# A change to a kernel

A Trainium2 kernel in raw Bass. Each change is traced through the code before it is run; then its result is given, and at the end why.

## The inputs

From the reference program:

~~~python
D_MODEL = 1024
BATCH = 1
SEQ = 256
DEPTH = 1
DEC_BATCH = 1
DEC_SEQ = 1024
PAST_LEN = 256
GRID_W = 64
N_HEADS = 8
HEAD_DIM = 64
V_DIM = 2 * HEAD_DIM
ATTN_WIDTH = N_HEADS * V_DIM
D_HYENA = D_MODEL // 2
HYENA_ORDER = 2
FILTER_EMB = 33
FILTER_HIDDEN = 64
D_FF = 4 * D_MODEL
ROPE_THETA = 10000.0
EPS = 1e-6
Q_BLOCK = 128
DECAY_TARGET = 1e-2
FAST_DECAY_PCT = 0.3
SLOW_DECAY_PCT = 1.5
Q_COLS = N_HEADS * 2 * HEAD_DIM
K_COLS = N_HEADS * 2 * HEAD_DIM
V_COLS = N_HEADS * V_DIM
HY_COLS = 3 * D_HYENA
GATE_COLS = 2 * D_MODEL
IN_COLS = Q_COLS + K_COLS + V_COLS + HY_COLS + GATE_COLS
SPLITS = (Q_COLS, Q_COLS + K_COLS, Q_COLS + K_COLS + V_COLS, Q_COLS + K_COLS + V_COLS + HY_COLS)
kernel_name = "diff_hyena_prefix_dit_step"
~~~

The reference program's inputs, by name, type and shape:

~~~text
x_prompt: float32 [1, 256, 1024]
x_sample: float32 [1, 1024, 1024]
cache_k: float32 [1, 1, 256, 8, 2, 64]
cache_v: float32 [1, 1, 256, 8, 128]
c: float32 [1, 1024]
c_ctx: float32 [1024]
w_ada: float32 [1, 1024, 6144]
b_ada: float32 [1, 6144]
norm1_g: float32 [1, 1024]
norm2_g: float32 [1, 1024]
w_in: float32 [1, 1024, 6656]
lam_q1: float32 [1, 64]
lam_k1: float32 [1, 64]
lam_q2: float32 [1, 64]
lam_k2: float32 [1, 64]
attn_subln_g: float32 [1, 128]
conv_w: float32 [1, 3, 1536]
conv_b: float32 [1, 1536]
filt_w1: float32 [1, 33, 64]
filt_b1: float32 [1, 64]
filt_w2: float32 [1, 64, 64]
filt_b2: float32 [1, 64]
filt_w3: float32 [1, 64, 2048]
filt_freq: float32 [1, 64]
hy_bias: float32 [1, 2, 512]
w_br_attn: float32 [1, 1024, 1024]
w_br_hy: float32 [1, 512, 1024]
w_out: float32 [1, 1024, 1024]
w_up: float32 [1, 1024, 4096]
w_down: float32 [1, 4096, 1024]
final_g: float32 [1024]
~~~

## The kernel

This version passes the check below. Parts that the changes do not touch are left out, as marked.

~~~python
from contextlib import ExitStack, contextmanager
import math
import numpy as np
import concourse.bass as bass
from concourse import mybir
F32 = mybir.dt.float32
F32R = mybir.dt.float32r
ALU = mybir.AluOpType
ACT = mybir.ActivationFunctionType
AX = mybir.AxisListType
P = 128
D = 1024
KD = D // P
CTX, LAT, PAST = 256, 1024, 256
T = CTX + LAT
TT = T // P
SEGS = [(0, CTX), (CTX, LAT)]
# ... lines 18 to 20 left out
HEADS, HD, VD = 8, 64, 128
# ... lines 22 to 33 left out
class Room:
    def __init__(self, nc, name, ctx):
        self.nc, self.name, self.ctx, self.sems = nc, name, ctx, []
    def sb(self, name, shape, dt=F32):
        return self.ctx.enter_context(self.nc.sbuf_tensor(f"{self.name}_{name}", shape, dt))
    def bank(self, name):
        return self.ctx.enter_context(self.nc.psum_tensor(f"{self.name}_{name}", [P, 512], F32))
    def sem(self, name):
        self.sems.append(self.nc.alloc_semaphore(name=f"{self.name}_{name}"))
        return self.sems[-1]
# ... lines 44 to 53 left out
def stage_consts(nc, g):
    LAM_INIT = 0.8 - 0.6 * math.exp(0.0)
    with stage(nc, "cst") as st:
        loaded, cleared, made, sig, done, lam_mm, lam_e = (
            st.sem(n) for n in ("loaded", "cleared", "made", "sig", "done", "lam_mm", "lam_e"))
# ... lines 59 to 91 left out
        def _(dve):
# ... lines 93 to 98 left out
            step(dve.tensor_tensor(g.silu[:], sg[:], raw[:], ALU.mult))
            step(dve.tensor_scalar(g.subln[:], g.subln[:], 1.0 - LAM_INIT, None, ALU.mult))
            dve.wait_ge(lam_mm, 1)
            step(dve.tensor_copy(lam_b[:], bank[:, 0:2 * HD]))
            step(dve.tensor_tensor(lam_p[:].rearrange("p a d -> p (a d)"), lam_b[:], bank[:, 2 * HD:4 * HD], ALU.mult))
            step(dve.tensor_reduce(lam_s[:], lam_p[:], AX.X, ALU.add))
            dve.wait_ge(lam_e, 1)
            step(dve.scalar_tensor_tensor(out=g.neg_lam[:], in0=lam_x[:, 1:2], scalar=-LAM_INIT, in1=lam_x[:, 0:1],
                                          op0=ALU.add, op1=ALU.subtract))
def stage_norm1(nc, g, h_hi, h_lo):
    with stage(nc, "n1") as st:
# ... lines 110 to 115 left out
        w_in, w_used, x_in, mod_mm, mod_done, ab_done = (
            st.sem(n) for n in ("w_in", "w_used", "x_in", "mod_mm", "mod_done", "ab_done"))
        w_ins = [w_in, st.sem("w_in1")]
# ... lines 119 to 138 left out
        def _(dve):
            dve.wait_ge(w_used, FIRST_ADA // NW)
            for s in range(2):
                m = dve.tensor_tensor(g.mod[:, 0:FIRST_ADA, s], pm[:, :, s], g.bada[:, 0:FIRST_ADA], ALU.add)
            m.then_inc(mod_done, 1)
            dve.wait_ge(mod_done, 1)
            for s in range(2):
                m = dve.scalar_tensor_tensor(out=ab[:, 0, :, s], in0=g.mod[:, KD:2 * KD, s], scalar=1.0,
                                             in1=g.n1[:], op0=ALU.add, op1=ALU.mult)
# ... lines 148 to 160 left out
def norm_buffers(st):
# ... lines 162 to 172 left out
    (b.squared, b.summed, b.token_sums, b.var_done, b.std_done, b.rstd_done, b.diag_done, b.spread, b.xn_done,
     b.hf_done, b.hi_done, b.lo_done) = (
        st.sem(n) for n in ("squared", "summed", "token_sums", "var_done", "std_done", "rstd_done", "diag_done",
# ... lines 176 to 184 left out
def norm_sum_dve(dve, g, b):
    for k in range(KD):
# ... lines 187 to 189 left out
        else:
            dve.wait_ge(b.summed, k)
            dve.tensor_tensor(b.acc[:], b.acc[:], b.sq[:, k % 2], ALU.add).then_inc(b.summed, 1)
    dve.wait_ge(b.token_sums, 1)
    dve.tensor_scalar(b.var[:], b.p_sum[:], 1.0 / D, EPS, ALU.mult, ALU.add).then_inc(b.var_done, 1)
# ... lines 195 to 197 left out
    for t in range(TT):
        m = dve.tensor_scalar(b.diag[:, t], g.ident[:], b.rstd[:, t:t + 1], None, ALU.mult)
# ... lines 200 to 203 left out
        mm = pe.matmul(b.p_sum[:, t:t + 1], b.acc[:, t * P:(t + 1) * P], g.ones[:, 0:1], start=True, stop=True)
    mm.then_inc(b.token_sums, 1)
    pe.wait_ge(b.diag_done, 1)
    for c, (at, n) in enumerate(CHUNKS):
# ... lines 208 to 211 left out
def norm_apply_dve(dve, x, b, affine):
    dve.wait_ge(b.spread, 1)
    for k in range(KD):
        if k >= 2:
            dve.wait_ge(b.lo_done, k - 1)
        for c, (at, n) in enumerate(CHUNKS):
            m = dve.tensor_tensor(b.xn[:, k % 2, at:at + n], x[:, k, at:at + n], b.p_r[c][:, 0:n], ALU.mult)
        m.then_inc(b.xn_done, 1)
        dve.wait_ge(b.xn_done, k + 1)
        for s, (at, n) in enumerate(SEGS):
            a, sh = affine(k, s)
            m = dve.tensor_scalar(b.hf[:, k % 2, at:at + n], b.xn[:, k % 2, at:at + n], a, sh, ALU.mult,
                                  ALU.add)
        m.then_inc(b.hf_done, 1)
def split_hi_act(act, b, hi):
    for k in range(KD):
        act.wait_ge(b.hf_done, k + 1)
        act.activation(hi[:, k, :], b.hf[:, k % 2], ACT.Copy).then_inc(b.hi_done, 1)
def split_lo_pool(pool, b, hi, lo):
    for k in range(KD):
        pool.wait_ge(b.hi_done, k + 1)
        pool.tensor_tensor(lo[:, k, :], b.hf[:, k % 2], hi[:, k, :], ALU.subtract).then_inc(b.lo_done, 1)
    pool.wait_ge(b.lo_done, KD)
def products(pe, out, w_hi, w_lo, x_hi, x_lo, first, last):
    pe.matmul(out, w_hi, x_hi, start=first, stop=False)
    pe.matmul(out, w_hi, x_lo, start=False, stop=False)
    return pe.matmul(out, w_lo, x_hi, start=False, stop=last)
def stage_project(nc, g, h_hi, h_lo):
# ... lines 240 to 242 left out
    with stage(nc, "prj") as st:
# ... lines 244 to 251 left out
        raw_in = [st.sem(f"raw_in{s}") for s in range(2)]
        wa_in = [st.sem(f"wa_in{s}") for s in range(2)]
        stored = [st.sem(f"stored{s}") for s in range(2)]
        hi_done, lo_done, chunk_mm, evac, ada_mm, ada_out, fin = (
            st.sem(n) for n in ("hi_done", "lo_done", "chunk_mm", "evac", "ada_mm", "ada_out", "fin"))
# ... lines 257 to 287 left out
        def _(act):
            def split(i, s):
                act.wait_ge(raw_in[s], 16 * i + 16)
                act.activation(w_hi[s][:], raw[s][:], ACT.Copy).then_inc(hi_done, 1)
            for s in range(2):
                split(0, s)
            with act.Fori(1, N // 2) as i:
                for s in range(2):
                    act.wait_ge(chunk_mm, (2 * i + s - 1) * NC)
                    split(i, s)
        @block.gpsimd
        def _(pool):
            with pool.Fori(0, N // 2) as i:
                for s in range(2):
                    pool.wait_ge(hi_done, 2 * i + s + 1)
                    pool.tensor_tensor(w_lo[s][:], raw[s][:], w_hi[s][:], ALU.subtract).then_inc(lo_done, 1)
# ... lines 304 to 328 left out
        def _(dve):
# ... lines 330 to 346 left out
            for s in range(2):
                m = dve.tensor_tensor(g.mod[:, FIRST_ADA:ADA_U, s], mod2[:, :, s], g.bada[:, FIRST_ADA:ADA_U],
                                      ALU.add)
            m.then_inc(fin, 1)
            dve.wait_ge(fin, 1)
def stage_values(nc, g, h_hi, h_lo):
    NB = D // 512
    with stage(nc, "val") as st:
# ... lines 355 to 359 left out
        raw_in = [st.sem(f"raw_in{j}") for j in range(2)]
        stored = [st.sem(f"stored{s}") for s in range(4)]
        hi_done, lo_done, mm_done, evac = (st.sem(n) for n in ("hi_done", "lo_done", "mm_done", "evac"))
# ... lines 363 to 381 left out
        def _(act):
            for n in range(NB):
                if n:
                    act.wait_ge(mm_done, n * TT)
                for j in range(2):
                    act.wait_ge(raw_in[j], 16 * (n + 1))
                    act.activation(w_hi[:, j * 4:j * 4 + 4, :], raw[j][:], ACT.Copy).then_inc(hi_done, 1)
        @block.gpsimd
        def _(pool):
            for n in range(NB * 2):
                pool.wait_ge(hi_done, n + 1)
                j = n % 2
                pool.tensor_tensor(w_lo[:, j * 4:j * 4 + 4, :], raw[j][:], w_hi[:, j * 4:j * 4 + 4, :],
                                   ALU.subtract).then_inc(lo_done, 1)
# ... lines 396 to 409 left out
        @block.vector
        def _(dve):
            for o in range(NB * TT):
                dve.wait_ge(mm_done, o + 1)
                if o >= 4:
                    dve.wait_ge(stored[o % 4], 16 * (o // 4))
                dve.tensor_copy(ob[o % 4][:], bank[o % 4][:]).then_inc(evac, 1)
CTX_Q, LAT_Q = CTX // P, LAT // P
UNITS = CTX_Q + LAT_Q
KEYS = CTX + PAST + LAT
PAIR = 2 * UNITS
TBLOCKS = 4
def unit_keys(u):
    return (0, CTX) if u % UNITS < CTX_Q else (CTX, PAST + LAT)
def key_chunks(n):
    return [(at, min(512, n - at)) for at in range(0, n, 512)]
def block_groups(u):
    nb = unit_keys(u)[1] // P
    return [(at, min(TBLOCKS, nb - at)) for at in range(0, nb, TBLOCKS)]
GROUPS_BEFORE, A_BEFORE, B_BEFORE = [0], [0], [0]
for _u in range(PAIR):
    _n = len(block_groups(_u))
    GROUPS_BEFORE.append(GROUPS_BEFORE[-1] + _n)
    B_BEFORE.append(B_BEFORE[-1] + _n // 2)
    A_BEFORE.append(A_BEFORE[-1] + _n - _n // 2)
PAIR_GROUPS, PAIR_A, PAIR_B = GROUPS_BEFORE[PAIR], A_BEFORE[PAIR], B_BEFORE[PAIR]
SPLIT_AT = 6
def stage_attention(nc, g, o_all, l0_all):
    with stage(nc, "att") as st:
        q_cos, q_sin = st.sb("qcos", [P, T]), st.sb("qsin", [P, LAT])
        k_cos, k_sin = st.sb("kcos", [P, LAT]), st.sb("ksin", [P, LAT])
        q_raw = [st.sb(f"qraw{s}", [P, T]) for s in range(2)]
        q_swp = [st.sb(f"qswp{s}", [P, LAT]) for s in range(2)]
        k_raw = [st.sb(f"kraw{s}", [P, KEYS]) for s in range(2)]
        k_swp = [st.sb(f"kswp{s}", [P, LAT]) for s in range(2)]
        v = [st.sb(f"v{s}", [P, KEYS // P, VD]) for s in range(2)]
        q_hi, q_lo = ([st.sb(f"q{x}{s}", [P, T], F32R) for s in range(2)] for x in ("hi", "lo"))
# ... lines 447 to 453 stand in the diff
        bank_a, bank_b = st.bank("turn_a"), st.bank("turn_b")
        tables_in, q_in, k_in, v_in = st.sem("tables_in"), *([st.sem(f"{n}_in{s}") for s in range(2)] for n in "qkv")
        prep, rotated, ready, split = (st.sem(n) for n in ("prep", "rotated", "ready", "split"))
        qk = [st.sem(f"qk{m}") for m in range(2)]
        maxed = [st.sem(f"maxed{m}") for m in range(2)]
# ... lines 459 to 468 stand in the diff
                sp.dma_start(q_raw[s][:], g.projT[h]).then_inc(q_in[s], 16)
                sp.dma_start(k_raw[s][:, 0:CTX], g.projT[h + HEADS, :, 0:CTX]).then_inc(k_in[s], 16)
                sp.dma_start(k_raw[s][:, CTX:CTX + PAST], g.d["cache_kT"][h]).then_inc(k_in[s], 16)
                sp.dma_start(k_raw[s][:, CTX + PAST:], g.projT[h + HEADS, :, CTX:]).then_inc(k_in[s], 16)
                for b in range(4):
                    dst, src = slice(32 * b, 32 * b + 32), slice(32 * (b ^ 1), 32 * (b ^ 1) + 32)
                    sp.dma_start(q_swp[s][dst], g.projT[h, src, CTX:]).then_inc(q_in[s], 16)
                    sp.dma_start(k_swp[s][dst], g.projT[h + HEADS, src, CTX:]).then_inc(k_in[s], 16)
            def load_v(h, s):
                sp.dma_start(v[s][:, 0:2], g.v_heads[h, :, 0:2]).then_inc(v_in[s], 16)
                sp.dma_start(v[s][:, 2:4], g.d["cache_v"][h]).then_inc(v_in[s], 16)
                sp.dma_start(v[s][:, 4:], g.v_heads[h, :, 2:]).then_inc(v_in[s], 16)
            for t, src in ((q_cos, g.d["q_cos"]), (q_sin, g.d["q_sin"]), (k_cos, g.d["k_cos"]), (k_sin, g.d["k_sin"])):
                sp.dma_start(t[:], src).then_inc(tables_in, 16)
            for s in range(2):
                load_qk(s, s)
                load_v(s, s)
            with sp.Fori(1, HEADS // 2) as i:
                for s in range(2):
                    sp.wait_ge(ready, 2 * i + s - 1)
                    load_qk(2 * i + s, s)
                    sp.wait_ge(pv, (2 * i + s - 1) * UNITS)
# ... lines 491 to 511 stand in the diff
            head(HEADS // 2 - 1, 1)
        @block.tensor
        def _(pe):
# ... lines 515 to 520 stand in the diff
                    pe.wait_ge(exped[m], i * PAIR + u)
                rows = slice(HD * m, HD * m + HD)
                for at, n in key_chunks(nk):
                    keys = slice(key0 + at, key0 + at + n)
                    mm = products(pe, scores[m][:, at:at + n], q_hi[s][rows, col:col + P], q_lo[s][rows, col:col + P],
                                  k_hi[s][rows, keys], k_lo[s][rows, keys], True, True)
                mm.then_inc(qk[m], 1)
            def turn(i, u, r, first):
                at, nb = block_groups(u)[r]
                if r == 0:
                    pe.wait_ge(combined, i * PAIR + u + 1)
                    if not first:
                        pe.wait_ge(moved_a, i * PAIR_A + A_BEFORE[u])
                elif r == 1:
                    if not first:
                        pe.wait_ge(o_out, i * PAIR + u)
                else:
                    pe.wait_ge(moved_a, i * PAIR_A + A_BEFORE[u] + 1)
                bank = bank_b if r == 1 else bank_a
                for b in range(nb):
                    mm = pe.transpose(bank[:, b * P:(b + 1) * P], a[:, (at + b) * P:(at + b + 1) * P], g.ident[:])
                mm.then_inc(turned, 1)
            def values(i, u):
                s = u // UNITS
                nb = unit_keys(u)[1] // P
                if u % UNITS == 0:
                    pe.wait_ge(v_in[s], 48 * (i + 1))
                pe.wait_ge(moved_a, i * PAIR_A + A_BEFORE[u + 1])
                if len(block_groups(u)) > 1:
                    pe.wait_ge(moved_b, i * PAIR_B + B_BEFORE[u + 1])
# ... lines 551 to 576 stand in the diff
            def exp_map(i, u, m, first):
                nk = unit_keys(u)[1]
                act.wait_ge(maxed[m], i * PAIR + u + 1)
                if not first:
                    act.wait_ge(combined, i * PAIR + u)
# ... lines 582 to 597 stand in the diff
            def output(i, u):
                act.wait_ge(pv, i * PAIR + u + 1)
                act.activation(o_all[:, bass.ds(i * PAIR + u, 1), :].rearrange("p u e -> p (u e)"), bank_b[:, 0:VD],
# ... lines 601 to 617 stand in the diff
                        split_head(i + 1, 0, False)
            split_head(0, 0, True)
            body(0, True, False)
# ... lines 621 to 628 stand in the diff
            def row_max(i, u, m, first):
                nk = unit_keys(u)[1]
                dve.wait_ge(qk[m], i * PAIR + u + 1)
                if not first:
                    dve.wait_ge(exped[m], i * PAIR + u)
                dve.tensor_reduce(nmax[:, m:m + 1], scores[m][:, 0:nk], AX.X, ALU.max, negate=True
                                  ).then_inc(maxed[m], 1)
# ... lines 636 to 644 stand in the diff
                c = i * PAIR + u
                for m in range(2):
                    dve.wait_ge(exped[m], c + 1)
                dve.reciprocal(rl1[:], l1[:]).then_inc(small, 1)
                dve.wait_ge(small, 2 * c + 1)
                dve.scalar_tensor_tensor(out=coef[:], in0=l0_all[:, bass.ds(c, 1)], scalar=rl1[:], in1=g.neg_lam[:],
                                         op0=ALU.mult, op1=ALU.mult).then_inc(small, 1)
                dve.wait_ge(small, 2 * c + 2)
                if not first:
                    dve.wait_ge(turned, i * PAIR_GROUPS + GROUPS_BEFORE[u])
                dve.scalar_tensor_tensor(out=a[:, 0:nk], in0=e[1][:, 0:nk], scalar=coef[:], in1=e[0][:, 0:nk],
# ... lines 656 to 671 stand in the diff
    N = HEADS * UNITS
    G = 2
    NG = N // G
    HG = UNITS // G
    with stage(nc, "an") as st:
        sq = st.sb("sq", [P, 2, UNITS, VD])
        ss, e2, var, std, scale = (st.sb(n, [P, N]) for n in ("ss", "e2", "var", "std", "scale"))
        oT = st.sb("oT", [P, 2, T])
        banks = [st.bank(f"t{i}") for i in range(4)]
        squared, summed, small, stdd, scaled, turned, out = (
            st.sem(n) for n in ("squared", "summed", "small", "stdd", "scaled", "turned", "out"))
        stored = [st.sem(f"stored{s}") for s in range(2)]
        block = st.block()
        @block.sync
        def _(sp):
            for h in range(HEADS):
                sp.wait_ge(out, (h + 1) * HG)
                sp.dma_start(g.oT[h], oT[:, h % 2]).then_inc(stored[h % 2], 16)
            for s in range(2):
                sp.wait_ge(stored[s], 16 * HEADS // 2)
        @block.scalar
        def _(act):
            for h in range(HEADS):
                if h >= 2:
                    act.wait_ge(summed, h - 1)
                act.activation(sq[:, h % 2], o_all[:, h * UNITS:(h + 1) * UNITS, :], ACT.Square).then_inc(squared, 1)
            act.wait_ge(small, 2)
            act.activation(std[:], var[:], ACT.Sqrt).then_inc(stdd, 1)
            for n in range(NG):
                h, u = divmod(n, HG)
                act.wait_ge(turned, n + 1)
                if h >= 2 and u == 0:
                    act.wait_ge(stored[h % 2], 16 * (h // 2))
                act.activation(oT[:, h % 2, u * G * P:(u + 1) * G * P], banks[n % 4][:, 0:G * P], ACT.Copy,
                               scale=g.subln[:]).then_inc(out, 1)
        @block.vector
        def _(dve):
            dve.tensor_tensor(e2[:], l0_all[:], l0_all[:], ALU.mult).then_inc(small, 1)
            for h in range(HEADS):
                dve.wait_ge(squared, h + 1)
                dve.tensor_reduce(ss[:, h * UNITS:(h + 1) * UNITS], sq[:, h % 2], AX.X, ALU.add).then_inc(summed, 1)
            dve.wait_ge(small, 1)
            dve.wait_ge(summed, HEADS)
            dve.scalar_tensor_tensor(out=var[:], in0=e2[:], scalar=EPS * VD, in1=ss[:], op0=ALU.mult, op1=ALU.add
# ... lines 716 to 719 left out
            for n in range(N):
                m = dve.tensor_scalar(o_all[:, n], o_all[:, n], scale[:, n:n + 1], VD ** 0.5, ALU.mult, ALU.mult)
# ... lines 722 to 732 left out
LAT_FT, CTX_FT = LAT // P, CTX // P
FTILES = LAT_FT + CTX_FT
HALF_T = [LAT // 2 // P, CTX // 2 // P]
# ... lines 736 to 752 left out
def stage_filters(nc, g):
    N = CTX + LAT
    NB = 4
    UN = filter_units()
    with stage(nc, "flt") as st:
# ... lines 758 to 777 left out
        names = ("loaded mlp_mm mlp hs w3s taps copied mixed split_hi split_lo tab_hi tab_lo spec_mm scaled fix made").split()
        loaded, mlp_mm, mlp, hs, w3s, taps, copied, mixed, split_hi, split_lo, tab_hi, tab_lo, spec_mm, scaled, fix, made = (
            st.sem(x) for x in names)
        raw_in = [st.sem(f"raw_in{s}") for s in range(2)]
        stored = [st.sem(f"stored{s}") for s in range(2)]
# ... lines 783 to 860 left out
        def _(act):
            act.wait_ge(loaded, 16 * LOADS)
            act.activation(w3_hi[:], w3[:], ACT.Copy).then_inc(w3s, 1)
# ... lines 864 to 867 left out
            act.activation(h_hi[:], h[:], ACT.Copy).then_inc(hs, 1)
            def table(m):
# ... lines 870 to 872 left out
                act.activation(t_hi[m % 2][:], raw[m % 2][:], ACT.Copy).then_inc(tab_hi, 1)
            for o in range(2):
                if o:
                    act.wait_ge(spec_mm, len(UN))
                for p in range(PAIRS):
# ... lines 878 to 881 left out
                    for i in range(2):
                        a = act.activation(cb[:, i], bank[2 * i + 1][:], ACT.Copy)
                    a.then_inc(copied, 1)
                    for i, x in enumerate(slots(p)):
                        if i == 0:
                            act.wait_ge(made, k + 1)
                        act.activation(x_hi[:, x], eo[:, i], ACT.Copy).then_inc(split_hi, 1)
# ... lines 889 to 891 left out
        def _(pool):
            pool.wait_ge(w3s, 1)
            pool.tensor_tensor(w3_lo[:], w3[:], w3_hi[:], ALU.subtract).then_inc(w3s, 1)
            pool.wait_ge(hs, 1)
            pool.tensor_tensor(h_lo[:], h[:], h_hi[:], ALU.subtract).then_inc(hs, 1)
            for o in range(2):
                for p in range(PAIRS):
                    for i, x in enumerate(slots(p)):
                        pool.wait_ge(split_hi, o * SLOTS[PAIRS] + SLOTS[p] + i + 1)
                        pool.tensor_tensor(x_lo[:, x], eo[:, i], x_hi[:, x], ALU.subtract).then_inc(split_lo, 1)
                for u in range(len(UN)):
                    m = o * len(UN) + u
                    pool.wait_ge(tab_hi, m + 1)
                    pool.tensor_tensor(t_lo[m % 2][:], raw[m % 2][:], t_hi[m % 2][:], ALU.subtract).then_inc(tab_lo, 1)
        @block.vector
        def _(dve):
            dve.wait_ge(loaded, 16 * LOADS)
            for layer in range(2):
                dve.wait_ge(mlp_mm, layer + 1)
                base = 5 * layer
                for i, (at, m) in enumerate(MLP_CH):
                    a = dve.tensor_scalar(y[:, at:at + m], bank[i][0:HID, 0:m], vec[:, layer:layer + 1], vec[:, 2:3],
                                          ALU.add, ALU.mult)
                a.then_inc(mlp, 1)
                dve.wait_ge(mlp, base + 1)
                dve.tensor_scalar(n[:], y[:], 1 / (2 * math.pi), ROUND, ALU.mult, ALU.add).then_inc(fix, 1)
                dve.wait_ge(fix, 2 * layer + 1)
                dve.tensor_scalar(n[:], n[:], -ROUND, None, ALU.add).then_inc(fix, 1)
                dve.wait_ge(fix, 2 * layer + 2)
                dve.scalar_tensor_tensor(out=y[:], in0=n[:], scalar=-TWO_PI_HI, in1=y[:], op0=ALU.mult, op1=ALU.add
                                         ).then_inc(mlp, 1)
                dve.wait_ge(mlp, base + 2)
                dve.scalar_tensor_tensor(out=y[:], in0=n[:], scalar=-TWO_PI_LO, in1=y[:], op0=ALU.mult, op1=ALU.add
# ... lines 925 to 932 left out
            def pair(o, p):
# ... lines 934 to 938 left out
                for i in range(2):
                    dve.tensor_tensor(t[:, i], bank[2 * i][:], cb[:, i], ALU.add)
                    a = dve.tensor_tensor(t[:, 2 + i], bank[2 * i][:], cb[:, i], ALU.subtract)
# ... lines 942 to 944 left out
                for i in range(2):
                    dst = t if lat else eo
                    dve.tensor_tensor(dst[:, i], t[:, i], decay[:, 2 * p + i], ALU.mult)
                    a = dve.tensor_tensor(dst[:, 2 + i], t[:, 2 + i], decay[:, 2 * p + i], ALU.mult)
                step(a)
                if lat:
                    for i in range(2):
                        dve.tensor_tensor(eo[:, 2 * i], t[:, 2 * i], t[:, 2 * i + 1], ALU.add)
                        a = dve.tensor_tensor(eo[:, 2 * i + 1], t[:, 2 * i], t[:, 2 * i + 1], ALU.subtract)
# ... lines 954 to 960 left out
            for o in range(2):
                for p in range(PAIRS):
                    pair(o, p)
                for u, (j, c) in enumerate(UN):
# ... lines 965 to 968 left out
                    dve.tensor_scalar(ob[m % 2][:], bank[4 + m % NB][:], wf[:, j:j + 1], None, ALU.mult
                                      ).then_inc(scaled, 1)
def stored_columns(mirror, tile):
    first, L, tile = (CTX, LAT, tile) if tile < HALF_T[0] else (0, CTX, tile - HALF_T[0])
    first += mirror * (L // 2)
    return slice(first + tile * P, first + (tile + 1) * P)
def folded_columns(mirror, tile):
    if not mirror:
        return stored_columns(mirror, tile)
    first, L, tile = (CTX, LAT, tile) if tile < HALF_T[0] else (0, CTX, tile - HALF_T[0])
    last = first + L - 1 - tile * P
    return slice(last, last - P if last >= P else None, -1)
def stage_short_conv(nc, g, z):
    NT = 3 * CHT
    PAD = T + 3
    with stage(nc, "sc") as st:
# ... lines 985 to 991 left out
        cached = st.sem("cached")
        cleared, w_in, mid, conv, turned, moved, x1_out = (
            st.sem(x) for x in ("cleared", "w_in", "mid", "conv", "turned", "moved", "x1_out"))
        u_in = [st.sem(f"u_in{s}") for s in range(2)]
        stored = [st.sem(f"stored{s}") for s in range(2)]
        block = st.block()
        AT = [(1, 0, CTX), (CTX + 2, CTX, LAT)]
# ... lines 999 to 1004 left out
        def _(sp):
            sp.dma_start(cw[:], g.d["conv"]).then_inc(w_in, 16)
            sp.dma_start(g.new_k, g.projT[Q_U:Q_U + K_U, :, 0:CTX]).then_inc(cached, 16)
            sp.dma_start(g.new_v, g.v[0:CTX // P]).then_inc(cached, 16)
# ... lines 1009 to 1028 left out
        def _(dve):
# ... lines 1030 to 1033 left out
            for n in range(NT):
# ... lines 1035 to 1039 left out
                for k, (col, tok, m) in enumerate(AT):
                    a = dve.tensor_scalar(acc[s][:, tok:tok + m], u[s][:, col:col + m], cw[:, n, 1:2], cw[:, n, 3:4],
                                          ALU.mult, ALU.add)
                a.then_inc(mid, 1)
                dve.wait_ge(mid, 2 * n + 1)
                for k, (col, tok, m) in enumerate(AT):
                    a = dve.scalar_tensor_tensor(out=acc[s][:, tok:tok + m], in0=u[s][:, col - 1:col - 1 + m],
                                                 scalar=cw[:, n, 0:1], in1=acc[s][:, tok:tok + m], op0=ALU.mult,
                                                 op1=ALU.add)
                a.then_inc(mid, 1)
                dve.wait_ge(mid, 2 * n + 2)
                for k, (col, tok, m) in enumerate(AT):
                    for at, to in ((0, slice(tok, tok + m // 2)),
                                   (m // 2, slice(tok + m - 1, tok + m // 2 - 1, -1))):
                        a = dve.scalar_tensor_tensor(out=dst[:, to], in0=u[s][:, col + 1 + at:col + 1 + at + m // 2],
                                                     scalar=cw[:, n, 2:3],
                                                     in1=acc[s][:, tok + at:tok + at + m // 2], op0=ALU.mult,
                                                     op1=ALU.add)
# ... lines 1058 to 1071 left out
        def _(act):
            for n, (src, mirror, tile) in enumerate(JOBS):
                act.wait_ge(turned, n + 1)
                dst = x1[:, mirror, tile] if src else z[mirror][:, tile]
                act.activation(dst, bank[n % 4][:], ACT.Copy).then_inc(moved, 1)
# ... lines 1077 to 1097 left out
def stage_hyena(nc, g, z):
    with stage(nc, "hy") as st:
# ... lines 1100 to 1112 left out
        (bias_in, runs, tab_hi, tab_lo, folded, fold_hi, fold_lo, fwd_read, g_ready, g_hi, g_lo, biased, p_copied,
         q_read, zdone, step_sem) = (st.sem(x) for x in names)
        raw_in = [st.sem(f"raw_in{s}") for s in range(2)]
        spec_in = [st.sem(f"spec_in{s}") for s in range(2)]
        gate_in = [st.sem(f"gate_in{s}") for s in range(2)]
# ... lines 1118 to 1195 left out
        def _(act):
            def table(m):
# ... lines 1198 to 1200 left out
                act.activation(t_hi[m % 2][:], raw[m % 2][:], ACT.Copy).then_inc(tab_hi, 1)
            def split_fold(n):
                act.wait_ge(folded, n + 1)
                act.activation(e_hi[:, n % HT], scr[n % 2][:, 0], ACT.Copy).then_inc(fold_hi, 1)
                act.activation(o_hi[:, n % HT], scr[n % 2][:, 1], ACT.Copy).then_inc(fold_hi, 1)
# ... lines 1206 to 1209 left out
            for o in range(2):
                for j in range(FTILES):
# ... lines 1212 to 1215 left out
                    act.activation(gc_hi[:, j], scr[n % 2][:, 0], ACT.Copy).then_inc(g_hi, 1)
                    act.activation(gs_hi[:, j], scr[n % 2][:, 2], ACT.Copy).then_inc(g_hi, 1)
                for i in range(HT):
# ... lines 1219 to 1224 left out
                    act.activation(p_sb[n % 2][:], bank[4 + 2 * (n % 2)][:], ACT.Copy).then_inc(p_copied, 1)
# ... lines 1226 to 1230 left out
        def _(pool):
            def table(m):
                pool.wait_ge(tab_hi, m + 1)
                pool.tensor_tensor(t_lo[m % 2][:], raw[m % 2][:], t_hi[m % 2][:], ALU.subtract).then_inc(tab_lo, 1)
            def split_fold(n):
                pool.wait_ge(fold_hi, 2 * n + 2)
                pool.tensor_tensor(e_lo[:, n % HT], scr[n % 2][:, 0], e_hi[:, n % HT], ALU.subtract)
                pool.tensor_tensor(o_lo[:, n % HT], scr[n % 2][:, 1], o_hi[:, n % HT], ALU.subtract
# ... lines 1239 to 1244 left out
            for o in range(2):
                for j in range(FTILES):
# ... lines 1247 to 1250 left out
                    pool.tensor_tensor(gc_lo[:, j], scr[n % 2][:, 0], gc_hi[:, j], ALU.subtract).then_inc(g_lo, 1)
                    pool.tensor_tensor(gs_lo[:, j], scr[n % 2][:, 2], gs_hi[:, j], ALU.subtract).then_inc(g_lo, 1)
                pool.wait_ge(g_lo, 2 * (o + 1) * FTILES)
                for i in range(HT):
# ... lines 1255 to 1257 left out
                    for h in range(2):
                        m = pool.tensor_tensor(scr[n % 2][:, 2 + h], z[h][:, i], bias[:, o], ALU.mult)
# ... lines 1260 to 1267 left out
        def _(dve):
# ... lines 1269 to 1273 left out
            def fold(n):
# ... lines 1275 to 1277 left out
                dve.tensor_tensor(scr[n % 2][:, 0], z[0][:, i], z[1][:, i], ALU.add)
                dve.tensor_tensor(scr[n % 2][:, 1], z[0][:, i], z[1][:, i], ALU.subtract).then_inc(folded, 1)
# ... lines 1280 to 1282 left out
            for o in range(2):
                for j in range(FTILES):
# ... lines 1285 to 1290 left out
                    dve.tensor_tensor(w[:, 0], c[:], sp_[:, 0], ALU.mult)
                    dve.tensor_tensor(w[:, 1], s[:], sp_[:, 1], ALU.mult)
                    dve.tensor_tensor(w[:, 2], s[:], sp_[:, spectra(j) - 1 if spectra(j) == SPEC else 0], ALU.mult)
                    dve.tensor_tensor(w[:, 3], c[:], sp_[:, 1], ALU.mult).then_inc(fwd_read, 1)
                    dve.wait_ge(fwd_read, n + 1)
                    dve.tensor_tensor(w[:, 0], w[:, 0], w[:, 1], ALU.subtract)
                    dve.tensor_tensor(w[:, 2], w[:, 2], w[:, 3], ALU.add).then_inc(g_ready, 1)
                for i in range(HT):
# ... lines 1299 to 1304 left out
                    dve.tensor_tensor(z[0][:, i], p_sb[n % 2][:], q[:], ALU.add)
                    dve.tensor_tensor(z[1][:, i], p_sb[n % 2][:], q[:], ALU.subtract).then_inc(q_read, 1)
                    dve.wait_ge(q_read, n + 1)
                    for h in range(2):
                        a = dve.tensor_tensor(z[h][:, i], z[h][:, i], scr[n % 2][:, 2 + h], ALU.add)
                    if o == 0:
                        step(a)
                        for h in range(2):
                            a = dve.tensor_tensor(z[h][:, i], z[h][:, i], gate[i % 2][:, h], ALU.mult)
# ... lines 1314 to 1317 left out
def stage_hyena_out(nc, g, z):
    JOBS = [(m, tile) for m in range(2) for tile in range(HT)]
    with stage(nc, "ho") as st:
# ... lines 1321 to 1323 left out
        x_in, turned, gated, stored = (st.sem(x) for x in ("x_in", "turned", "gated", "stored"))
# ... lines 1325 to 1340 left out
        def _(dve):
            dve.wait_ge(x_in, 16)
            for n, (m, tile) in enumerate(JOBS):
                dve.wait_ge(turned, n + 1)
                cols = folded_columns(m, tile)
                dve.tensor_tensor(o[:, :, cols], bank[n % 4][:].rearrange("p (c t) -> p c t", c=CHT),
                                  x2[:, :, stored_columns(m, tile)], ALU.mult).then_inc(gated, 1)
GATE1, SHIFT2, SCALE2, GATE2 = (n * KD for n in (2, 3, 4, 5))
SEG_OF = [0, 1, 1]
def stage_merge(nc, g):
    K = HEADS + CHT
    with stage(nc, "mg") as st:
# ... lines 1353 to 1359 left out
        raw_in, o_in, gate_in, stored = ([st.sem(f"{n}{s}") for s in range(2)] for n in
                                         ("raw_in", "o_in", "gate_in", "stored"))
        hi_done, lo_done, o_h, o_l, sig, mm, gated, summed = (
            st.sem(x) for x in ("hi_done", "lo_done", "oh_h", "oh_l", "sig", "mm", "gated", "summed"))
# ... lines 1364 to 1392 left out
        def _(act):
            def weights(n):
# ... lines 1395 to 1398 left out
                act.activation(w_hi[s][:], raw[s][:], ACT.Copy).then_inc(hi_done, 1)
# ... lines 1400 to 1405 left out
            for k in range(K):
                act.wait_ge(o_in[k % 2], 16 * (k // 2 + 1))
                act.activation(o_hi[:, k], o_raw[k % 2][:], ACT.Copy).then_inc(o_h, 1)
# ... lines 1409 to 1414 left out
        def _(pool):
            def weights(n):
                pool.wait_ge(hi_done, n + 1)
                pool.tensor_tensor(w_lo[n % 2][:], raw[n % 2][:], w_hi[n % 2][:], ALU.subtract).then_inc(lo_done, 1)
            weights(0)
            weights(1)
            for n in range(KD):
                for c, (at, m) in enumerate(CHUNKS):
                    pool.wait_ge(gated, n * NC + c + 1)
                    gt = gate[n % 2]
                    pool.tensor_tensor(gt[:, 0, at:at + m], gt[:, 0, at:at + m], gt[:, 1, at:at + m], ALU.add
# ... lines 1426 to 1443 left out
        def _(dve):
            for k in range(K):
                dve.wait_ge(o_h, k + 1)
                dve.tensor_tensor(o_lo[:, k], o_raw[k % 2][:], o_hi[:, k], ALU.subtract).then_inc(o_l, 1)
            for n in range(KD):
                dve.wait_ge(sig, n + 1)
                for c, (at, m) in enumerate(CHUNKS):
                    dve.wait_ge(mm, n * NC + c + 1)
                    for h in range(2):
                        part = gate[n % 2][:, h, at:at + m]
                        a = dve.tensor_tensor(part, part, bank[h][c][:, 0:m], ALU.mult)
                    a.then_inc(gated, 1)
def stage_out(nc, g, x1):
    with stage(nc, "ou") as st:
# ... lines 1458 to 1463 left out
        raw_in, m_in = ([st.sem(f"{n}{s}") for s in range(2)] for n in ("raw_in", "m_in"))
        x_in, hi_done, lo_done, m_h, m_l, mm, added = (
            st.sem(x) for x in ("x_in", "hi_done", "lo_done", "m_h", "m_l", "mm", "added"))
# ... lines 1467 to 1480 left out
        def _(act):
            def weights(n):
# ... lines 1483 to 1486 left out
                act.activation(w_hi[s][:], raw[s][:], ACT.Copy).then_inc(hi_done, 1)
            weights(0)
            for k in range(KD):
                act.wait_ge(m_in[k % 2], 16 * (k // 2 + 1))
                act.activation(m_hi[:, k], m_raw[k % 2][:], ACT.Copy).then_inc(m_h, 1)
# ... lines 1492 to 1494 left out
        def _(pool):
            for n in range(KD):
                pool.wait_ge(hi_done, n + 1)
                pool.tensor_tensor(w_lo[n % 2][:], raw[n % 2][:], w_hi[n % 2][:], ALU.subtract).then_inc(lo_done, 1)
# ... lines 1499 to 1514 left out
        def _(dve):
            for k in range(KD):
                dve.wait_ge(m_h, k + 1)
                dve.tensor_tensor(m_lo[:, k], m_raw[k % 2][:], m_hi[:, k], ALU.subtract).then_inc(m_l, 1)
            dve.wait_ge(x_in, 16)
            for n in range(KD):
                for c, (at, m) in enumerate(CHUNKS):
                    o = n * NC + c
                    dve.wait_ge(mm, o + 1)
                    dve.scalar_tensor_tensor(out=x1[:, n, at:at + m], in0=bank[o % BANKS][:, 0:m],
                                             scalar=g.mod[:, GATE1 + n, SEG_OF[c]:SEG_OF[c] + 1],
                                             in1=x1[:, n, at:at + m], op0=ALU.mult, op1=ALU.add).then_inc(added, 1)
            dve.wait_ge(added, KD * NC)
def stage_norm2(nc, g, x1, h_hi, h_lo):
    with stage(nc, "n2") as st:
        a = st.sb("a", [P, KD, 2])
        a_done = st.sem("a_done")
# ... lines 1532 to 1537 left out
        def _(dve):
            for s in range(2):
                m = dve.scalar_tensor_tensor(out=a[:, :, s], in0=g.mod[:, SCALE2:SCALE2 + KD, s], scalar=1.0,
                                             in1=g.n2[:], op0=ALU.add, op1=ALU.mult)
# ... lines 1542 to 1552 left out
def stage_mlp(nc, g, x1, h_hi, h_lo):
# ... lines 1554 to 1563 left out
    with stage(nc, "ml") as st:
# ... lines 1565 to 1571 left out
        raw_in = [st.sem(f"raw_in{s}") for s in range(2)]
        hi_done, lo_done, mm, relu, squared, u_h, u_l, added = (
            st.sem(x) for x in ("hi_done", "lo_done", "mm", "relu", "squared", "u_h", "u_l", "added"))
# ... lines 1575 to 1586 left out
        def _(act):
            def weights(i, k, first):
# ... lines 1589 to 1592 left out
                elif not first:
                    act.wait_ge(mm, (i - 1) * OUTS + outs_after(U + k - 2))
                act.activation(w_hi[kk % 2][:], raw[kk % 2][:], ACT.Copy).then_inc(hi_done, 1)
            def group(i, first, last):
                for k in range(U):
                    if not (last and k == U - 1):
                        weights(i, k + 1, first)
                    if k >= UP_U:
                        continue
                    for c, (at, m) in enumerate(CHUNKS):
# ... lines 1603 to 1608 left out
                        act.activation(u_hi[:, k, at:at + m], sq[o % 2][:, 0:m], ACT.Copy).then_inc(u_h, 1)
# ... lines 1610 to 1615 left out
        def _(pool):
            def weights(i, k):
                pool.wait_ge(hi_done, i * U + k + 1)
                pool.tensor_tensor(w_lo[k % 2][:], raw[k % 2][:], w_hi[k % 2][:], ALU.subtract).then_inc(lo_done, 1)
            def group(i, last):
                for k in range(U):
# ... lines 1622 to 1625 left out
                    for c, (at, m) in enumerate(CHUNKS):
                        o = k * NC + c
                        pool.wait_ge(u_h, i * UP_O + o + 1)
                        pool.tensor_tensor(u_lo[:, k, at:at + m], sq[o % 2][:, 0:m], u_hi[:, k, at:at + m],
                                           ALU.subtract).then_inc(u_l, 1)
# ... lines 1631 to 1689 left out
def stage_final(nc, g, x1):
    with stage(nc, "fi") as st:
        nrm = norm_buffers(st)
        scaled, stored = st.sem("scaled"), st.sem("stored")
# ... lines 1694 to 1787 left out
def rope_tables():
# ... lines 1789 to 1793 left out
    cos, sin = np.cos(both), np.sin(both)
    cos, sin = np.concatenate([cos] * 4), np.concatenate([-sin, sin, -sin, sin])
    q_cos = np.concatenate([np.ones((P, CTX)), cos], axis=1) * HD ** -0.5
# ... lines 1797 to 1912 left out
~~~

## The check

Each version is built for the chip and then run in the instruction-level simulator with its race detector on. The run must end, and the outputs must be finite and agree with the reference within bounds. A version can fail by a data race, a semaphore race, a deadlock, NaN or inf, wrong values, a read of memory that it has not written, or a refusal by the build. The simulator fills memory that was never written with NaN and refuses most reads of bytes that still belong to an earlier tile. The race detector takes semaphore waits and drains, with what follows from them, as order. Queue order serves between TensorE's matmuls and transposes, except in the row-tile case below; on another engine it does not order a compute instruction's write after an earlier compute instruction's read, whatever the distance. It also counts as data races, when nothing orders them, two engines on one PSUM bank and 32-partition quadrant, reads included; two matmuls from different row tiles of one tiling mode into one bank and quadrant; and two Pool instructions in which different Q7 cores both read or both write the same 16 partitions, the cores being counted from each operand's start partition. A wait on an engine's compute instruction covers its earlier compute instructions. Most reads of SBUF or PSUM bytes last written under another tensor's name are refused, padding included.

## Change 1, to the kernel above

~~~diff
--- before.py
+++ after.py
@@ -447,7 +447,7 @@
         k_hi, k_lo = ([st.sb(f"k{x}{s}", [P, KEYS], F32R) for s in range(2)] for x in ("hi", "lo"))
         e = [st.sb(f"e{m}", [P, PAST + LAT]) for m in range(2)]
         a = st.sb("a", [P, PAST + LAT])
-        aT = st.sb("aT", [P, (PAST + LAT) // P, P])
+        aT = [st.sb(f"aT{s}", [P, (PAST + LAT) // P, P]) for s in range(2)]
         nmax = st.sb("nmax", [P, 2])
         l1, rl1, coef = (st.sb(n, [P, 1]) for n in ("l1", "rl1", "coef"))
         scores = [st.ctx.enter_context(nc.psum_tensor(f"att_s{m}", [P, 3 * 512], F32)) for m in range(2)]
@@ -459,10 +459,13 @@
         exped = [st.sem(f"exped{m}") for m in range(2)]
         small, combined, turned, moved_a, moved_b, pv, o_out = (
             st.sem(n) for n in ("small", "combined", "turned", "moved_a", "moved_b", "pv", "o_out"))
+        prep_q, q0_split = st.sem("prep_q"), st.sem("q0_split")
         block = st.block()
         PREP = 2
         Q_DMAS = 5
         K_DMAS = 7
+        def before(i, u, n):
+            return (i, u - n) if u >= n else (i - 1, PAIR + u - n)
         @block.sync
         def _(sp):
             def load_qk(h, s):
@@ -491,21 +494,24 @@
                     load_v(2 * i + s, s)
         @block.gpsimd
         def _(pool):
-            def head(i, s):
+            def head(i, s, shared=False):
                 done = (2 * i + s) * PREP
                 parts = ((q_raw[s][:], q_raw[s][:, CTX:], q_cos, q_swp[s], q_sin, q_in[s], Q_DMAS),
                          (k_raw[s][:, CTX + PAST:], k_raw[s][:, CTX + PAST:], k_cos, k_swp[s], k_sin, k_in[s], K_DMAS))
                 for j, (full, lat, cos, swp, sin, came, dmas) in enumerate(parts):
+                    if shared and j == 0:
+                        continue
                     pool.wait_ge(came, 16 * dmas * (i + 1))
                     pool.tensor_tensor(full, full, cos[:], ALU.mult)
-                    pool.tensor_tensor(swp[:], swp[:], sin[:], ALU.mult).then_inc(prep, 1)
+                    pool.tensor_tensor(swp[:], swp[:], sin[:], ALU.mult).then_inc(prep, 1 + shared)
                     pool.wait_ge(prep, done + j + 1)
                     pool.tensor_tensor(lat, lat, swp[:], ALU.add).then_inc(rotated, 1)
                 pool.wait_ge(split, 2 * (2 * i + s) + 2)
-                pool.tensor_tensor(q_lo[s][:], q_raw[s][:], q_hi[s][:], ALU.subtract)
+                if not shared:
+                    pool.tensor_tensor(q_lo[s][:], q_raw[s][:], q_hi[s][:], ALU.subtract)
                 pool.tensor_tensor(k_lo[s][:], k_raw[s][:], k_hi[s][:], ALU.subtract).then_inc(ready, 1)
             pool.wait_ge(tables_in, 64)
-            head(0, 0)
+            head(0, 0, True)
             with pool.Fori(0, HEADS // 2 - 1) as i:
                 head(i, 1)
                 head(i + 1, 0)
@@ -515,6 +521,8 @@
             def qk_map(i, u, m, first):
                 s, col = u // UNITS, (u % UNITS) * P
                 key0, nk = unit_keys(u)
+                if m == 0 and first:
+                    pe.wait_ge(q0_split, 1)
                 if m == 0 and u % UNITS == 0:
                     pe.wait_ge(ready, 2 * i + s + 1)
                 if not first:
@@ -551,26 +559,25 @@
                 elif not (isinstance(i, int) and i == 0 and u == 0):
                     pe.wait_ge(o_out, i * PAIR + u)
                 for b in range(nb):
-                    mm = pe.matmul(bank_b[:, 0:VD], aT[:, b], v[s][:, unit_keys(u)[0] // P + b], start=(b == 0),
+                    mm = pe.matmul(bank_b[:, 0:VD], aT[u % 2][:, b], v[s][:, unit_keys(u)[0] // P + b], start=(b == 0),
                                    stop=(b == nb - 1))
                 mm.then_inc(pv, 1)
-            def back(i, u, r0, r1):
-                for r in range(r0, min(r1, len(block_groups(u)))):
+            def turns(i, u):
+                for r in range(len(block_groups(u))):
                     turn(i, u, r, isinstance(i, int) and i == 0 and u == 0)
             def body(i, peeled):
                 for u in range(PAIR):
-                    j, w = (i, u - 1) if u else (i - 1, PAIR - 1)
-                    qk_map(i, u, 0, peeled and u == 0)
-                    if not (peeled and u == 0):
-                        back(j, w, 0, 1)
-                    qk_map(i, u, 1, peeled and u == 0)
-                    if not (peeled and u == 0):
-                        back(j, w, 1, 3)
-                        values(j, w)
+                    for m in range(2):
+                        qk_map(i, u, m, peeled and u == 0)
+                    if not (peeled and u < 2):
+                        values(*before(i, u, 2))
+                    if not (peeled and u < 1):
+                        turns(*before(i, u, 1))
             body(0, True)
             with pe.Fori(1, HEADS // 2) as i:
                 body(i, False)
-            back(HEADS // 2 - 1, PAIR - 1, 0, 3)
+            values(HEADS // 2 - 1, PAIR - 2)
+            turns(HEADS // 2 - 1, PAIR - 1)
             values(HEADS // 2 - 1, PAIR - 1)
         @block.scalar
         def _(act):
@@ -582,16 +589,16 @@
                 l = l0_all[:, bass.ds(i * PAIR + u, 1)] if m == 0 else l1[:]
                 act.activation(e[m][:, 0:nk], scores[m][:, 0:nk], ACT.Exp, bias=nmax[:, m:m + 1],
                                accum_out=l).then_inc(exped[m], 1)
-            def move(i, u, r, first):
+            def move(i, u, r):
                 at, nb = block_groups(u)[r]
                 act.wait_ge(turned, i * PAIR_GROUPS + GROUPS_BEFORE[u] + r + 1)
-                if r == 0 and not first:
-                    act.wait_ge(pv, i * PAIR + u)
-                act.activation(aT[:, at:at + nb], bank_a[:, 0:nb * P], ACT.Copy).then_inc(moved_a, 1)
+                if r == 0 and not (isinstance(i, int) and i == 0 and u < 2):
+                    act.wait_ge(pv, i * PAIR + u - 1)
+                act.activation(aT[u % 2][:, at:at + nb], bank_a[:, 0:nb * P], ACT.Copy).then_inc(moved_a, 1)
             def split_head(i, s, first):
                 if not first:
                     act.wait_ge(qk[1], (2 * i + s - 1) * UNITS)
-                act.wait_ge(rotated, 2 * (2 * i + s) + 1)
+                act.wait_ge(rotated, 2 * (2 * i + s) + (2 if first and s == 0 else 1))
                 act.activation(q_hi[s][:], q_raw[s][:], ACT.Copy).then_inc(split, 1)
                 act.wait_ge(rotated, 2 * (2 * i + s) + 2)
                 act.activation(k_hi[s][:], k_raw[s][:], ACT.Copy).then_inc(split, 1)
@@ -601,17 +608,14 @@
                                ACT.Copy).then_inc(o_out, 1)
             def body(i, peeled, last):
                 for u in range(PAIR):
-                    j, w = (i, u - 1) if u else (i - 1, PAIR - 1)
-                    start = peeled and u == 0
-                    second = peeled and u == 1
-                    if not start:
-                        move(j, w, 0, second)
-                    exp_map(i, u, 0, start)
-                    if not start and len(block_groups(w)) > 2:
-                        move(j, w, 2, second)
-                    exp_map(i, u, 1, start)
-                    if not start:
-                        output(j, w)
+                    exp_map(i, u, 0, peeled and u == 0)
+                    if not (peeled and u < 2):
+                        output(*before(i, u, 2))
+                    if not (peeled and u < 1):
+                        move(*before(i, u, 1), 0)
+                    exp_map(i, u, 1, peeled and u == 0)
+                    if not (peeled and u < 1) and len(block_groups(before(0, u, 1)[1])) > 2:
+                        move(*before(i, u, 1), 2)
                     if u == SPLIT_AT:
                         split_head(i, 1, peeled)
                     if u == UNITS + SPLIT_AT and not last:
@@ -621,8 +625,9 @@
             with act.Fori(1, HEADS // 2 - 1) as i:
                 body(i, False, False)
             body(HEADS // 2 - 1, False, True)
+            output(HEADS // 2 - 1, PAIR - 2)
             for r in (0, 2):
-                move(HEADS // 2 - 1, PAIR - 1, r, False)
+                move(HEADS // 2 - 1, PAIR - 1, r)
             output(HEADS // 2 - 1, PAIR - 1)
         @block.vector
         def _(dve):
@@ -636,9 +641,9 @@
             def move(i, u):
                 at, nb = block_groups(u)[1]
                 dve.wait_ge(turned, i * PAIR_GROUPS + GROUPS_BEFORE[u] + 2)
-                if not (isinstance(i, int) and i == 0 and u == 0):
-                    dve.wait_ge(pv, i * PAIR + u)
-                dve.tensor_copy(aT[:, at:at + nb].rearrange("p b q -> p (b q)"), bank_b[:, 0:nb * P]
+                if not (isinstance(i, int) and i == 0 and u < 2):
+                    dve.wait_ge(pv, i * PAIR + u - 1)
+                dve.tensor_copy(aT[u % 2][:, at:at + nb].rearrange("p b q -> p (b q)"), bank_b[:, 0:nb * P]
                                 ).then_inc(moved_b, 1)
             def combine(i, u, first):
                 nk = unit_keys(u)[1]
@@ -656,16 +661,24 @@
                                          op0=ALU.mult, op1=ALU.add).then_inc(combined, 1)
             def body(i, peeled):
                 for u in range(PAIR):
-                    j, w = (i, u - 1) if u else (i - 1, PAIR - 1)
-                    start = peeled and u == 0
-                    row_max(i, u, 0, start)
-                    row_max(i, u, 1, start)
-                    if not start and len(block_groups(w)) > 1:
-                        move(j, w)
-                    combine(i, u, start)
+                    if not (peeled and u < 1):
+                        combine(*before(i, u, 1), peeled and u == 1)
+                    for m in range(2):
+                        row_max(i, u, m, peeled and u == 0)
+                    if not (peeled and u < 1) and len(block_groups(before(0, u, 1)[1])) > 1:
+                        move(*before(i, u, 1))
+            dve.wait_ge(tables_in, 64)
+            dve.wait_ge(q_in[0], 16 * Q_DMAS)
+            dve.tensor_tensor(q_raw[0][:], q_raw[0][:], q_cos[:], ALU.mult)
+            dve.tensor_tensor(q_swp[0][:], q_swp[0][:], q_sin[:], ALU.mult).then_inc(prep_q, 1)
+            dve.wait_ge(prep_q, 1)
+            dve.tensor_tensor(q_raw[0][:, CTX:], q_raw[0][:, CTX:], q_swp[0][:], ALU.add).then_inc(rotated, 1)
+            dve.wait_ge(split, 1)
+            dve.tensor_tensor(q_lo[0][:], q_raw[0][:], q_hi[0][:], ALU.subtract).then_inc(q0_split, 1)
             body(0, True)
             with dve.Fori(1, HEADS // 2) as i:
                 body(i, False)
+            combine(HEADS // 2 - 1, PAIR - 1, False)
             move(HEADS // 2 - 1, PAIR - 1)
             dve.wait_ge(o_out, HEADS * UNITS)
 def stage_attn_norm(nc, g, o_all, l0_all):
~~~

### Trace

1. The hunks in order.
 - `aT` becomes two buffers, `[P, 10, P]` fp32 each.
 - New semaphores `prep_q` and `q0_split`; helper `before`.
 - Pool `head(0, 0, True)` skips the q part and the `q_lo[0]` subtract, and increments `prep` by 2.
 - PE waits `q0_split` before the first qk.
 - PE `values` reads `aT[u % 2]`; the body becomes qk(u), values(u-2), turns(u-1).
 - ACT `move` waits `pv` one unit lower. The first q split waits `rotated` 2. The body is exp 0, output(u-2), move r0(u-1), exp 1, move r2(u-1), with a new tail.
 - DVE `move` writes `aT[u % 2]`. The body is combine(u-1), row_max(u), move(u-1). A prologue rotates and splits q of head 0 in `q_raw[0]`, `q_swp[0]`, `q_lo[0]`.

2. Space. `aT` grows by 10*128*4 = 5120 bytes per partition. The stage's printed large buffers come to 139264 bytes with the growth, and `o_all` adds 80*128*4 = 40960, giving 180224. The usable space is about 208 KiB, about 32 KiB more; the other resident tensors are not all printed, so no refusal can be shown. PSUM stays at 6 + 2 = 8 banks.

3. Does the two-slot `aT` get overwritten early? Move for unit u waits `pv >= i*PAIR + u - 1`, so values(u-2), the last reader of that slot, is finished. For u = 2, `pv >= 1` covers values(0). For i = 1, u = 0, `pv >= 19` covers unit 18, the same parity since PAIR is 20. For i = 0, u < 2 both slots are fresh. The reader waits `moved_a` up to `A_BEFORE[u + 1]` and `moved_b` likewise. This holds in both directions.

4. `bank_b` sharing. PE order in trip u is values(u-2), then turns(u-1). Turn r = 1 of unit u-1 waits `o_out >= u-1`, which is output(u-2), issued in ACT trip u after exp(u, 0). Values for a multi-group unit waits `moved_b`; a single-group unit waits `o_out` at its own u, hence the preceding output. `bank_a` is held by the `moved_a` waits. Each PSUM handover has a wait.

5. Can the new interleaving lock? In trip u, combine(u-1) needs `exped` u on both maps and turns(u-2), which PE issues in trip u-1. Turns(u-2) needs combine(u-2), output(u-3) and move r0(u-2), all issued by trip u-1. Output(u-3) needs values(u-3), earlier in the same PE trip. Exp(u, m) needs `combined >= u`, issued by DVE before row_max(u). Values(u-2) needs moves from trip u-1. Every dependency points to earlier work or the same trip without a loop. Tail: PE values(78), turns(79), values(79); ACT output(78), moves of 79, output(79); DVE combine(79), move(79). With r = 1 of unit 79 waiting output(78), this drains.

6. Buffers `e`, `l1`, `a`. Exp(u, m) overwrites `e[m]` after `combined >= u`, so combine(u-1) has read it; `l1` goes the same way. Combine(u-1) overwrites `a` after turned `GROUPS_BEFORE[u-1]`, the end of turns(u-2). The `first` flag falls on unit 0 only. `nmax` is guarded by `exped[m]`.

7. Counts of the prologue. `prep`: head(0, 0) increments by 2 and waits 0 + 1 + 1 = 2; head(0, 1) has `done` = 2 and waits 3, then 4. `rotated`: before `split` reaches 2, Pool gives one (k) and DVE gives one (q). ACT waits 2, so both are needed whatever their order, and Pool cannot give a second until `split >= 2`. The value 3 then comes from Pool's q of head 1. No count can be met by a wrong set.

8. DVE prologue on its own queue. The two multiplies are followed by `wait_ge(prep_q, 1)`, which covers both; the add increments `rotated`; `wait_ge(split, 1)` follows ACT's q split, which waited `rotated` 2 and so follows the add. Operands are SBUF, F32 and F32R, starting at partition 0. PE waits `q0_split` before reading `q_lo[0]`, and `ready` for the k side. The first reads are written and ordered.

9. Who overwrites `q_raw[0]` next, and what does that writer wait for? In SP's loop at i = 1, s = 0: `sp.wait_ge(ready, 2 * i + s - 1)` is `ready >= 1`, then `load_qk(2, 0)` issues `dma_start(q_raw[0][:], g.projT[h])`. Formerly Pool subtracted `q_hi[0]` from `q_raw[0]` before the subtract carrying `ready`, so the wait covered that read. Now the read is DVE's `tensor_tensor(q_lo[0][:], q_raw[0][:], q_hi[0][:], ALU.subtract).then_inc(q0_split, 1)`.

10. Does `ready >= 1` follow from that DVE read by another path? Pool's increment needs `split >= 2`. Those two come from ACT, which waited `rotated` 2, and that reaches back to the DVE add only. The DVE subtract comes after `split >= 1` and signals `q0_split`, which only PE is shown waiting for. Before `load_qk(2, 0)` SP has issued only initial loads, with no wait on anything after `q0_split`; its `pv` wait comes after this load. So the DMA write and the DVE read have no order. The Trainium skill's overview says engines run in parallel and synchronize only through semaphores.

11. Neighbours in the same load. `q_swp[0]` is last read by the DVE add, before `rotated`, hence before `ready`: ordered. `k_raw[0]` and `k_swp[0]` are read by Pool and ACT before `ready`: ordered. `q_in[0]` increments for head 2 come after DVE's wait for 80, by the same chain. Pool's head(1, 0) later multiplies in `q_raw[0]` after the DMA; that chain also carries no edge from the DVE subtract. The later `q_hi[0]` rewrite waits for `qk[1] >= 10`, which follows PE's `q0_split` wait.

12. Weighing. The pipelining closes, as do the counts and the slots. One fault stands: moving the head 0 `q_lo` subtract to DVE took its read of `q_raw[0]` out from under `ready`, leaving the reload of head 2 unordered with it. The missing edge exists on every schedule, so the detector should report it even if the DMA lands late. The forecast is a data race on `q_raw[0]`.

Verdict before the run: it fails with a data race (chance of passing: 5 in 100).

### Result

The version failed with a data race.

~~~text
RaceCondition: Single-core race (core 0)
WRITE(att_qraw0) without proper synchronization with prior op READ(att_qraw0) which is DVE instruction #740, but this WRITE is only synchronized with DVE instructions through #739. The current op is SDMA packets on HWDGE queue of SP (qSPDynamicHW) engines 0,1,2,3,4,5,6,7,8,9,10,11,12,13,14,15 (#417 on engine 0).
Prior Instruction I-9274 : DVE TensorTensor wait:S[att_split]>=1 out=[dt.float32r@att_qlo0_set:[[1280, 128], [1, 1280]]] in=[dt.float32@att_qraw0_set:[[1280, 128], [1, 1280]], dt.float32r@att_qhi0_set:[[1280, 128], [1, 1280]]] op=AluOpType.subtract  update:S[att_q0_split]++1
Current Instruction I-6105 :  SP DMACopy out=[dt.float32@att_qraw0_set:[[1280, 128], [1, 1280]], R64[SP_bcreg0_lo:SP_bcreg0_hi]] in=[dt.float32@s_projT_set:R[SP_tmp_6103][[1280, 128], [1, 1280]], R64[SP_bcreg0_lo:SP_bcreg0_hi]] queue=qSPDynamicHW mode=Copy oob_is_err=True cce_op=AluOpType.bypass single_packet=False ant_dge_precooked=True  update:S[att_q_in0]+=16
~~~

## Trying a fix

Steps 9 and 10 found this fault. The read is DVE instruction #740, I-9274, which updates `att_q0_split`; the write is SP's reload I-6105 of `att_qraw0`, ordered only through DVE #739. SP needs a wait for `q0_split` before its first reload.

~~~diff
--- before.py
+++ after.py
@@ -487,4 +487,5 @@
                 load_qk(s, s)
                 load_v(s, s)
+            sp.wait_ge(q0_split, 1)
             with sp.Fori(1, HEADS // 2) as i:
                 for s in range(2):
~~~

The increment of `q0_split` rides on the DVE subtract, so every reload follows its read, and Pool's later multiply in `q_raw[0]` inherits the order through `q_in[0]`. The initial loads that DVE needs are issued before the new wait, so no cycle forms. No count or space changes. What remains is a second race hidden behind the first, though the handovers of `aT`, `bank_b` and `e` recount cleanly. Chance of passing: 89 in 100.

The patched version passed the check.

The run confirms that `sp.wait_ge(q0_split, 1)` closes the race and uncovers no second one; the patched version was not run on a chip. It cures the fault: the first reload of `q_raw[0]` now follows the DVE read, and the overlap given up is the hazard itself. The wait also holds the other reloads behind it, such as those of `k_raw[0]` and `q_swp[0]`, which were already ordered without it. Change 1 stays whole. Pool could instead have waited for `q0_split` before its `k_lo[0]` subtract that increments `ready`.

## Why change 1 failed

The deciding rule is in the check: semaphore waits and drains, with what follows from them, count as order. The Trainium skill's overview agrees: engines run in parallel and synchronize only through semaphores. A chip therefore has the same hazard, a reload landing under the read and corrupting `q_lo[0]`. Before the change, the subtract sat on Pool ahead of the instruction carrying `ready`, and a wait on an engine's compute instruction covers its earlier compute instructions.

The trace in hindsight. The forecast before the first run was right. Steps 9 and 10 decided it, naming the exact pair and the missing edge.

Step 11 has one false clause: Pool's head(1, 0) chain "also carries no edge from the DVE subtract". It does. Before head(1, 0), Pool runs head(0, 1), which waits `split >= 4`. ACT reaches those splits at `u == SPLIT_AT` (6), after `exp_map` waited `maxed[m] >= 7`. DVE's `row_max` for unit 6 follows the subtract on the DVE queue, so that wait covers it. SP's first reload of `q_raw[0]` had no such chain.

Step 2 left the total of resident tensors open. The version reached the simulator, so the build did not refuse it. The patched version passed, which settles the slot, bank, count and deadlock doubts of steps 3 to 8 for this check.

To carry over. When a read moves to another engine, find the next writer of the buffer and check that its waits reach, directly or through a chain of waits, the read itself or a later compute instruction on the new engine, not merely an earlier instruction there.
